# A change to a kernel

A Trainium2 kernel in raw Bass. Each change is traced through the code before it is run; then its result is given, and at the end why.

## The inputs

From the reference program:

~~~python
D_MODEL = 1024
BATCH = 1
SEQ = 2048
DEPTH = 1
GRID_W = 64
CTX_LEN = 256
RET_HEAD_DIM = 128
RET_WIDTH = D_MODEL // 2
RET_HEADS = RET_WIDTH // RET_HEAD_DIM
RET_CHUNK = 128
RET_EPS = 1e-5
ROPE_BASE = 10000.0
RWKV_HEAD_DIM = 64
RWKV_WIDTH = D_MODEL // 2
RWKV_HEADS = RWKV_WIDTH // RWKV_HEAD_DIM
DECAY_LORA = 64
ICLR_LORA = 64
GATE_LORA = 128
RWKV_EPS = 64e-5
N_EXPERTS = 16
EXPERT_FF = 1024
CAPACITY_FACTOR = 2
N_MOD = 6
NORM_EPS = 1e-6
STATE_SIZES = (RET_WIDTH, RET_WIDTH, RWKV_WIDTH, RWKV_WIDTH, DECAY_LORA, ICLR_LORA)
QUERY_SIZES = (RET_WIDTH, RET_WIDTH, RWKV_WIDTH, GATE_LORA, 2 * D_MODEL)
STATE_COLS = sum(STATE_SIZES)
IN_COLS = STATE_COLS + sum(QUERY_SIZES)
SHIFT_STATE_COLS = 2 * RWKV_WIDTH + DECAY_LORA + ICLR_LORA
SHIFT_QUERY_COLS = RWKV_WIDTH + GATE_LORA
SHIFT_COLS = SHIFT_STATE_COLS + SHIFT_QUERY_COLS
kernel_name = 'hybrid_retention_rwkv7_ecmoe_dit_layer'
_drawn_inputs = setup_inputs
def setup_inputs(seed: int = 0) -> dict:
    key = jax.random.key(seed)
    ks = iter(jax.random.split(key, 32))
    f32 = jnp.float32
    def nrm(shape, scale):
        return scale * jax.random.normal(next(ks), shape, f32)
    L, D = DEPTH, D_MODEL
    ret_init = jnp.log(-jnp.log1p(-(2.0 ** (-5.0 - jnp.arange(RET_HEADS, dtype=f32)))))
    return {
        'x': nrm((BATCH, SEQ, D), 1.0),
        'c': nrm((BATCH, D), 1.0),
        'ctx': nrm((BATCH, CTX_LEN, D), 1.0),
        'c_ctx': nrm((D,), 1.0),
        'w_mod': nrm((L, D, N_MOD * D), 0.5 * D ** -0.5),
        'b_mod': nrm((L, N_MOD * D), 0.02),
        'norm_g': 1.0 + nrm((L, 4, D), 0.05),
        'w_in': nrm((L, D, IN_COLS), D ** -0.5),
        'ret_log_decay': ret_init[None, None, :] + nrm((L, 2, RET_HEADS), 0.1),
        'ret_gn_g': 1.0 + nrm((L, RET_WIDTH), 0.05),
        'rwkv_mu': jax.random.uniform(next(ks), (L, 2, SHIFT_COLS), f32, 0.0, 0.5),
        'rwkv_k_k': 0.85 + nrm((L, RWKV_WIDTH), 0.05),
        'rwkv_k_a': 1.0 + nrm((L, RWKV_WIDTH), 0.05),
        'rwkv_r_k': nrm((L, RWKV_WIDTH), 0.1),
        'rwkv_w0': jax.random.uniform(next(ks), (L, 2, RWKV_WIDTH), f32, -6.0, 0.0),
        'rwkv_w2': nrm((L, 2, DECAY_LORA, RWKV_WIDTH), 0.5 * DECAY_LORA ** -0.5),
        'rwkv_a0': nrm((L, 2, RWKV_WIDTH), 0.1),
        'rwkv_a2': nrm((L, 2, ICLR_LORA, RWKV_WIDTH), ICLR_LORA ** -0.5),
        'rwkv_g2': nrm((L, GATE_LORA, RWKV_WIDTH), GATE_LORA ** -0.5),
        'rwkv_ln_g': 1.0 + nrm((L, RWKV_WIDTH), 0.05),
        'rwkv_ln_b': nrm((L, RWKV_WIDTH), 0.02),
        'w_br_ret': nrm((L, RET_WIDTH, D), RET_WIDTH ** -0.5),
        'w_br_rwkv': nrm((L, RWKV_WIDTH, D), RWKV_WIDTH ** -0.5),
        'w_out': nrm((L, D, D), D ** -0.5),
        'w_router': nrm((L, D, N_EXPERTS), D ** -0.5),
        'w_gate': nrm((L, N_EXPERTS, D, EXPERT_FF), D ** -0.5),
        'w_up': nrm((L, N_EXPERTS, D, EXPERT_FF), D ** -0.5),
        'w_down': nrm((L, N_EXPERTS, EXPERT_FF, D), EXPERT_FF ** -0.5),
    }
def setup_inputs(seed=0):
    import zlib
    import numpy as np
    out = dict(_drawn_inputs(seed))
    spreads = {}
    factors = {'rwkv_ln_b': 7.867, 'rwkv_a0': 3.592, 'rwkv_w2': 2.667}
    for name, (base, spread) in spreads.items():
        noise = np.random.default_rng([zlib.crc32(name.encode()), seed]).standard_normal(out[name].shape)
        drawn = base * np.exp(spread * noise) if base else spread * noise
        out[name] = jnp.asarray(drawn.astype(out[name].dtype))
    for name, factor in factors.items():
        out[name] = (out[name] * factor).astype(out[name].dtype)
    return out
~~~

## The kernel

This version passes the check below. Parts that the changes do not touch are left out, as marked.

~~~python
from contextlib import ExitStack
import numpy as np
import concourse.bass as bass
from concourse import mybir
F32 = mybir.dt.float32
F32R = mybir.dt.float32r
BF16 = mybir.dt.bfloat16
F16 = mybir.dt.float16
I32 = mybir.dt.int32
U32 = mybir.dt.uint32
ALU = mybir.AluOpType
ACT = mybir.ActivationFunctionType
AX = mybir.AxisListType
P = 128
D = 1024
KT = D // P
# ... lines 17 to 21 left out
WH, WD = 8, 64
HALF = 512
NE, CAP, FF = 16, 256, 1024
# ... lines 25 to 33 left out
class Room:
# ... lines 35 to 48 left out
    def sb(self, name, shape, dt=F32):
        return self.stack.enter_context(self.nc.sbuf_tensor(f"{self.tag}__{name}", list(shape), dt))
    def ps(self, name, shape, dt=F32):
        return self.stack.enter_context(self.nc.psum_tensor(f"{self.tag}__{name}", list(shape), dt))
    def sem(self, name, start=None):
        self.sems.append((self.nc.alloc_semaphore(f"{self.tag}__{name}"), self.start if start is None else start))
# ... lines 55 to 76 left out
def projection(nc, T):
    EARLY = 2 * D // 256
    with Room(nc, "prj") as room:
        ident = room.sb("ident", [P, P])
# ... lines 81 to 87 left out
        xin = [room.sb(f"xin{u}", [P, D]) for u in range(3)]
        ones, g2 = room.sb("ones", [P, P]), room.sb("g2", [P, HALF])
        mu, par = room.sb("mu", [P, 14, 2]), room.sb("par", [P, 3, 4])
        w_in = [room.sem(f"w_in{u}", start=0) for u in range(3)]
        x_in = [room.sem(f"x_in{u}", start=0) for u in range(3)]
        chan_in = room.sem("chan_in", start=0)
        small = room.sb("small", [P, P])
        early = {n: nc.alloc_semaphore(f"prj__{n}") for n in (
            "zeroed", "const_in", "rows_in", "silu_ok", "turn_ok", "cond_ok", "made", "moved", "added", "mod_ok")}
        early["wm_in"] = [nc.alloc_semaphore(f"prj__wm_in{g}") for g in range(EARLY)]
        project(nc, T, ident, pick, rowmod, scale, biasT, cond, (w, w_in), (xin, x_in), (ones, g2, mu, par, chan_in), (small, gain, early))
def rwkv_chunks(nc, T, hold):
    C, HC, NG, GH, LEV, B = P, 64, 2, 4, 5, 4
    SLABS = 2 * NT
    LAST = SLABS - 1
    with Room(nc, "rwc") as room:
        sb, sem = room.sb, room.sem
        ident = hold["ident"]
        ident2 = sb("ident2", [P, HC])
        ident2b = sb("ident2b", [P, HC], F16)
        ones32 = sb("ones32", [P, 32])
        quad = sb("quad", [P, 2, 4, HC])
        level = sb("level", [P, 2, LEV, HC])
        first = sb("first", [P, 2, HC])
        firstb = sb("firstb", [P, 2, HC], F16)
        scanm = sb("scanm", [P, 4, C])
        w2 = sb("w2", [P, 2, HALF])
        a2 = sb("a2", [P, 2, HALF])
        names = ("kS", "kkn", "kka", "vS", "rS", "rrk")
        ld = [{n: sb(f"{n}{d}", [P, 4, C]) for n in names} for d in range(2)]
        wS = [sb(f"wS{d}", [P, C]) for d in range(2)]
        aS = [sb(f"aS{d}", [P, C]) for d in range(2)]
        sg, L, D, D2, e_bk, e_rho, e_al, av, kd, bb, bon = [sb(n, [P, 4, C]) for n in (
            "sg", "L", "D", "D2", "e_bk", "e_rho", "e_al", "av", "kd", "bb", "bon")]
        AR = [sb(f"AR{u}", [P, 4, 2, C]) for u in range(B)]
        beta, kappa = [sb(n, [P, 4, C]) for n in ("beta", "kappa")]
        BK = [sb(f"BK{u}", [P, WH, 4, HC]) for u in range(B)]
        beta_t, kappa_t, v_t = [[sb(f"{n}{u}", [P, HALF]) for u in range(B)] for n in ("beta_t", "kappa_t", "v_t")]
        ATb, Tb, TTb, Xb, ErH, TTh = [sb(n, [P, NG, GH, HC], F16) for n in ("ATb", "Tb", "TTb", "Xb", "ErH", "TTh")]
        T32, TT32, ImT, Er = [sb(n, [P, NG, GH, HC]) for n in ("T32", "TT32", "ImT", "Er")]
# ... lines 128 to 134 stand in the diff
        dl = [sb(f"dl{d}", [P, 4]) for d in range(2)]
        bo = sb("bo", [P, C])
        XB, TP = [[room.ps(f"{n}{g}", [P, 512]) for g in range(NG)] for n in ("XB", "TP")]
        TTP, EB = [room.ps(n, [P, 512]) for n in ("TTP", "EB")]
        PB = [room.ps(f"PB{t}", [P, 512]) for t in range(2)]
        MB, RB = (XB, TP), (EB, PB[0])
        f4 = lambda b: b[:, :].rearrange("p (h c) -> p h c", h=4)
        h4 = lambda b: b[:, 0:256].rearrange("p (h c) -> p h c", h=4)
        halves = lambda a: a[:, :, :].rearrange("p q (s c) -> p q s c", s=2)
        side = lambda s: slice(HC * s, HC * s + HC)
        part = lambda k, q: slice(256 * k + WD * q, 256 * k + WD * q + WD)
        head = lambda q, e: slice(P * q + WD * e, P * q + WD * e + WD)
        turn_of = lambda j, t: t if j % 2 == 0 else 1 - t
# ... lines 148 to 155 stand in the diff
        S = {n: sem(n) for n in N}
        y_out, b_out = [sem(f"y_out{t}") for t in range(2)], sem("b_out")
        block = room.block()
        NLD = 8
        NCONST = 9
        def at(name, j, k=None):
            return N[name] * j + (N[name] if k is None else k) + START
        def slab_at(j):
            i, d = j // 2, j % 2
            return i * C if d == 0 else (NT + 1 - i) % NT * C
        @block.sync
        def _(sp):
            def low_rank(d):
                for t, m in ((w2, "rwkv_w2"), (a2, "rwkv_a2")):
                    sp.dma_start(t[0:64, d, :], T[m][0, d]).then_inc(low_in[d], 16)
            def low_rank_rows(d):
                sp.wait_ge(low_ok, d + 1 + START)
                for t, b in ((w2, "rwkv_w0"), (a2, "rwkv_a0")):
                    sp.dma_start(t[64:65, d, :], T[b][0, d:d + 1, :]).then_inc(low_in[d], 16)
            def load(j):
                d, c = j % 2, slab_at(j)
                sp.dma_start(wS[d][0:64, :], T["waS"][0:64, ds(c, C)]).then_inc(lws[d], 16)
                sp.dma_start(aS[d][0:64, :], T["waS"][64:128, ds(c, C)]).then_inc(lws[d], 16)
                if j == 0:
                    low_rank(0)
                    low_rank_rows(0)
                    sp.dma_start(scanm[:, :, :], T["scanm"]).then_inc(scan_in, 16)
                for n in names:
                    rows = T[n][:, ds(c, C)].rearrange("(q p) t -> p q t", p=P)
                    if n != "vS":
                        sp.dma_start(ld[d][n][:, :, :], rows).then_inc(lds[d], 16)
                        continue
                    sp.dma_start(ld[d][n][0:HC, :, :], rows[0:HC, :, :]).then_inc(lds[d], 16)
                    for s in range(2):
                        sp.dma_start(ld[d][n][HC:P, :, side(s)], rows[HC:P, :, side(1 - s)]).then_inc(lds[d], 16)
            def store_bonus(j):
                sp.wait_ge(S["bonc"], at("bonc", j))
                sp.dma_start(T["bonus"][j % 2, :, ds(slab_at(j), C)], bo[:, :]).then_inc(b_out, 16)
            def store_rows(j, t):
                s = turn_of(j, t)
                sp.wait_ge(S[f"yc{t}"], at(f"yc{t}", j))
                heads = T["y"][j % 2, ds(slab_at(j) + HC * s, HC), :].rearrange("t (q e c) -> t e q c", q=4, e=2)
                for e in range(2):
                    sp.dma_start(heads[:, e, :, :], yo[t][side(e ^ s), :].rearrange("t (q c) -> t q c", q=4)).then_inc(y_out[t], 16)
            load(0)
            sp.dma_start(ident[:, :], T["ident"]).then_inc(const_in, 16)
            sp.dma_start(ident2[:, :], T["ident2"]).then_inc(const_in, 16)
            sp.dma_start(ones32[:, :], T["head_ones32"]).then_inc(const_in, 16)
            for s in range(2):
                sp.dma_start(first[side(s), :, :], T["first"][0:HC, :, 0:HC]).then_inc(const_in, 16)
                sp.dma_start(quad[side(s), :, :, :], T["quad"][0:HC, :, :, 0:HC]).then_inc(const_in, 16)
                sp.dma_start(level[side(s), :, :, :], T["level"][0:HC, :, 0:LEV, 0:HC]).then_inc(const_in, 16)
# ... lines 208 to 210 left out
            for h in range(SLABS + 3):
                if h + 2 < SLABS:
                    for n in ("am", "kd1", "kd2", "bd", "al", "rho", "bonp", "trm"):
# ... lines 214 to 217 left out
                if exists(h - 3):
                    store_rows(h - 3, 1)
                if exists(h - 2):
# ... lines 221 to 239 left out
        def _(gp):
# ... lines 241 to 248 left out
            for d in range(2):
                gp.memset(Hb[d][:, :, :], 0.0)
# ... lines 251 to 253 left out
            def bonus(j):
                gp.wait_ge(lds[j % 2], 16 * NLD * (j // 2 + 1) + START)
                gp.wait_ge(S["kd2"], at("kd2", j))
                if j:
                    gp.wait_ge(S["bonm"], at("bonm", j - 1))
                gp.tensor_tensor(bon[:, :, :], ld[j % 2]["rrk"][:, :, :], kd[:, :, :], ALU.mult).then_inc(S["bonp"], 1)
            def alpha(j):
                gp.wait_ge(S["eal"], at("eal", j))
                if j >= B:
                    gp.wait_ge(S["rhm1"], at("rhm1", j - B))
# ... lines 264 to 267 left out
            def residue(j, g):
                gp.wait_ge(S["t32"], at("t32", j, g + 1))
                if j:
                    gp.wait_ge(S["ed"], at("ed", j - 1, g + 1))
                gp.tensor_tensor(ImT[:, g, :, :], ident2[:, None, :].to_broadcast([P, GH, HC]), T32[:, g, :, :],
                                 ALU.subtract).then_inc(S["imt"], 1)
            def rounded_inverse(j):
                gp.wait_ge(S["tt32"], at("tt32", j))
                if j:
                    gp.wait_ge(S["gm"], at("gm", j - 1, 2))
# ... lines 278 to 293 left out
        def _(act):
            cp = lambda out, in_, n: act.activation(out, in_, ACT.Copy).then_inc(S[n], 1)
            def decays(j):
                act.wait_ge(S["um"], at("um", j))
# ... lines 298 to 300 left out
            def learning(j):
                act.wait_ge(S["am"], at("am", j))
# ... lines 303 to 323 left out
            def carry(j):
                act.wait_ge(S["fld"], at("fld", j))
                if j >= B:
                    act.wait_ge(S["hup0"], at("hup0", j - B))
                act.activation(F[j % B][:, :, :, :], fl[:, :, :, None].to_broadcast([P, 2, 4, WD]), ACT.Exp, scale=-DEC).then_inc(S["fex"], 1)
            def coupling(j, g):
                act.wait_ge(S["m1d"], at("m1d", j, 2 * g + 2))
                if j:
                    act.wait_ge(S["xm"], at("xm", j - 1))
                cp(ATb[:, g, :, :], BK[j % B][:, GH * g:GH * g + GH, 0, :], "atb")
            def turned(j, k):
                act.wait_ge(S["trm"], at("trm", j, k + 1))
                if j >= B:
                    act.wait_ge(S["sm1"], at("sm1", j - B))
                dst, src = ((v_t, TTP), (beta_t, XB[0]), (kappa_t, XB[1]))[k]
                cp(dst[j % B][:, :], src[:, :], "trc")
            def bonus(j):
                act.wait_ge(S["bonm"], at("bonm", j))
# ... lines 342 to 344 left out
            def copies(l, j):
                for g in range(NG):
                    if l:
                        act.wait_ge(S["tm"], at("tm", j, 2 * (l - 1) + g + 1))
                    else:
                        act.wait_ge(S["t0m"], at("t0m", j, g + 1))
                    cp(Tb[:, g, :, :], h4(TP[g]), "tbc")
                if l:
                    act.wait_ge(S["ttm"], at("ttm", j, l))
# ... lines 354 to 357 left out
            def solved(j, t):
                act.wait_ge(S[f"uum{t}"], at(f"uum{t}", j))
                cp(U[t][:, :], PB[t][:, 0:256], f"uc{t}")
# ... lines 361 to 365 left out
            def inverses(j):
                for g in range(NG):
                    act.wait_ge(S["tm"], at("tm", j, 2 * LEV - 1 + g))
                    if j:
                        act.wait_ge(S["em"], at("em", j - 1, g + 1))
                        act.wait_ge(S["imt"], at("imt", j - 1, g + 1))
                    cp(T32[:, g, :, :], h4(TP[g]), "t32")
                act.wait_ge(S["ttm"], at("ttm", j))
                if j:
                    act.wait_ge(S["gd"], at("gd", j - 1))
# ... lines 376 to 394 left out
            for h in range(SLABS + 2):
                n, inverting, prepare = h + 1, h < SLABS, h + 1 < SLABS
                if exists(h - 2):
# ... lines 398 to 400 left out
                if exists(h - 2):
# ... lines 402 to 408 left out
                if exists(h - 1):
# ... lines 410 to 414 left out
                if exists(h - 2):
                    outputs(h - 2, 1)
                if exists(h - 1):
# ... lines 418 to 426 left out
                if exists(h - 1):
# ... lines 428 to 441 left out
        def _(ve):
            tt = ve.tensor_tensor
# ... lines 444 to 455 left out
            def centred(j):
# ... lines 457 to 460 left out
                tt(halves(D), halves(L), halves(L)[:, :, :, 31:32].to_broadcast([P, 4, 2, HC]), ALU.subtract).then_inc(S["dd"], 1)
            def key2(j):
                ve.wait_ge(S["kd1"], at("kd1", j))
                tt(kd[:, :, :], kd[:, :, :], ld[j % 2]["kS"][:, :, :], ALU.add).then_inc(S["kd2"], 1)
            def exclusive(j):
                ve.wait_ge(S["dd"], at("dd", j))
                tt(D2[:, :, :], D[:, :, :], sg[:, :, :], ALU.subtract).then_inc(S["dd2"], 1)
            def removal(j):
                ve.scalar_tensor_tensor(bb[:, :, :], av[:, :, :], -1.0, ld[j % 2]["kkn"][:, :, :], ALU.mult, ALU.mult).then_inc(S["bd"], 1)
            def carried(j):
# ... lines 471 to 478 left out
                tt(fl[:, 0, :], enter[:, :, s], dl[d][:, :], ALU.add)
                tt(fl[:, 1, :], enter[:, :, o], leave[:, :, s], ALU.add).then_inc(S["fld"], 1)
                ve.wait_ge(S["fld"], at("fld", j))
                ve.tensor_copy(dl[d][:, :], leave[:, :, o]).then_inc(S["dld"], 1)
            def scaled_lower(j):
                ve.wait_ge(S["ebk"], at("ebk", j))
                ve.wait_ge(S["bd"], at("bd", j))
                if j:
                    ve.wait_ge(S["trm"], at("trm", j - 1))
                tt(beta[0:HC, :, :], bb[0:HC, :, :], e_bk[0:HC, :, :], ALU.mult)
            def scaled(j):
                ve.wait_ge(S["kd2"], at("kd2", j))
                for out, rows, signal in ((beta, bb, "betad"), (kappa, kd, "kappad")):
                    if out is kappa:
                        tt(out[0:HC, :, :], rows[0:HC, :, :], e_bk[0:HC, :, :], ALU.mult)
                    for s in range(2):
                        ins = tt(out[HC:P, :, side(s)], rows[HC:P, :, side(1 - s)], e_bk[HC:P, :, side(1 - s)], ALU.mult)
                    ins.then_inc(S[signal], 1)
            def masked(j, z):
                ve.wait_ge(S["m1"], at("m1", j, z + 1))
                if j >= B:
                    ve.wait_ge(S["ym1"], at("ym1", j - B))
                for o in range(2):
                    tt(BK[j % B][:, GH * z + o:GH * z + o + 3:2, :, :].rearrange("p q k c -> p q (k c)"),
                       MB[z][o][:, :].rearrange("p (q m) -> p q m", q=2),
                       quad[:, j % 2, :, :].rearrange("p k c -> p (k c)")[:, None, :].to_broadcast([P, 2, 4 * HC]), ALU.mult).then_inc(S["m1d"], 1)
            def seeds(j, g):
                ve.wait_ge(S["atb"], at("atb", j, g + 1))
                if j:
                    ve.wait_ge(S["ttm"], at("ttm", j - 1))
                tt(Xb[:, g, :, :], ATb[:, g, :, :], firstb[:, j % 2, None, :].to_broadcast([P, GH, HC]), ALU.mult).then_inc(S["xb0"], 1)
                ve.wait_ge(S["xb0"], at("xb0", j, g + 1))
                tt(TTb[:, g, :, :], Xb[:, g, :, :], ident2b[:, None, :].to_broadcast([P, GH, HC]), ALU.add).then_inc(S["tt0"], 1)
            def levels(l, j):
                for g in range(NG):
                    ve.wait_ge(S["xm"], at("xm", j, 2 * l + g + 1))
                    tt(Xb[:, g, :, :], h4(XB[g]), level[:, j % 2, l, None, :].to_broadcast([P, GH, HC]), ALU.mult).then_inc(S["xd"], 1)
            def errors(j, g):
                ve.wait_ge(S["em"], at("em", j, g + 1))
                ve.wait_ge(S["imt"], at("imt", j, g + 1))
                tt(Er[:, g, :, :], h4(RB[g]), ImT[:, g, :, :], ALU.add).then_inc(S["ed"], 1)
            def rounded_error(j, g):
                ve.wait_ge(S["ed"], at("ed", j, g + 1))
                ve.tensor_copy(ErH[:, g, :, :], Er[:, g, :, :]).then_inc(S["erc"], 1)
            def refine(r, j, g):
                ve.wait_ge(S["gm"], at("gm", j, 2 * r + g + 1))
                if r == 1:
                    ve.wait_ge(S["tti"], at("tti", j))
                tt(Gr[j % 2][:, g, :, :], h4(RB[g]), (TTm if r == 1 else TT32)[:, g, :, :], ALU.add).then_inc(S["gd"], 1)
            def state(j, t):
# ... lines 529 to 538 stand in the diff
                part(0)
            ve.wait_ge(zero_ok, 1 + START)
            carried(0)
            scaled_lower(0)
            scaled(0)
            ve.wait_ge(const_in, 16 * NCONST + START)
            ve.wait_ge(copy_ok, 2 + START)
            for z in range(2):
                masked(0, z)
            for g in range(NG):
                seeds(0, g)
            running(1)
            for h in range(SLABS + 2):
                n, inverting, prepare = h + 1, h < SLABS, h + 1 < SLABS
                if inverting:
                    levels(0, h)
                if exists(h - 1):
                    refine(1, h - 1, 0)
                    refine(1, h - 1, 1)
                if prepare:
                    centred(n)
                if inverting:
                    levels(1, h)
                if prepare:
                    exclusive(n)
                if prepare:
                    key1(n)
                    removal(n)
                if inverting:
                    levels(2, h)
                if prepare:
                    key2(n)
                if exists(h - 2) and exists(h):
                    state(h - 2, 1)
                if prepare:
                    scaled_lower(n)
                if inverting:
                    levels(3, h)
                if prepare:
                    scaled(n)
                    carried(n)
# ... lines 580 to 583 left out
                if exists(h - 1):
# ... lines 585 to 598 left out
        def _(pe):
            mm = pe.matmul
            def decays(j):
# ... lines 602 to 607 left out
                for q in range(4):
                    m = mm(f4(PB[1])[:, q, :], w2[:, d, q * P:q * P + P], wS[d][:, :], start=True, stop=True)
                m.then_inc(S["um"], 1)
            def learning(j):
                d = j % 2
                pe.wait_ge(S["sgu"], at("sgu", j))
                for q in range(4):
                    m = mm(f4(PB[1])[:, q, :], a2[:, d, q * P:q * P + P], aS[d][:, :], start=True, stop=True)
                m.then_inc(S["am"], 1)
            def pairs(j, z):
                u = j % B
                if z == 0:
                    for n in ("betad", "kappad", "al", "rho"):
                        pe.wait_ge(S[n], at(n, j))
                    if j:
                        pe.wait_ge(S["xd"], at("xd", j - 1))
                elif j:
                    pe.wait_ge(S["t32"], at("t32", j - 1))
                for q in (2 * z, 2 * z + 1):
                    for k, src in enumerate((beta, kappa)):
                        for e in range(2):
                            for s in range(2):
                                c = 256 * (q % 2) + 128 * k
                                m = mm(MB[z][s][side(e ^ s), c:c + 128].rearrange("p (a c) -> p a c", a=2), src[side(e), q, side(e ^ s)],
                                       AR[u][side(e), q, :, side(s)], start=True, stop=True)
                m.then_inc(S["m1"], 1)
            def turn(j, k):
# ... lines 635 to 638 left out
                else:
                    pe.wait_ge(S["m1d"], at("m1d", j, k))
                dst, src = ((TTP, ld[j % 2]["vS"]), (XB[0], beta), (XB[1], kappa))[k]
                for q in range(4):
                    m = pe.transpose(f4(dst)[:, q, :], src[:, q, :], ident[:, :])
                m.then_inc(S["trm"], 1)
            def bonus(j):
                pe.wait_ge(S["trc"], at("trc", j, 2))
                pe.wait_ge(S["bonp"], at("bonp", j))
                for q in range(4):
                    m = mm(XB[0][32 * q:32 * q + 32, 0:C], ones32[:, :], bon[:, q, :], start=True, stop=True, skip_group_check=True)
                m.then_inc(S["bonm"], 1)
            def inverse_seed(j):
                pe.wait_ge(S["m1d"], at("m1d", j))
                pe.wait_ge(S["trc"], at("trc", j, 1))
                for g in range(NG):
                    pe.wait_ge(S["tt0"], at("tt0", j, g + 1))
                    for h in range(GH):
                        for z in map(side, range(2)):
                            mm(h4(TP[g])[z, h, :], TTb[z, g, h, :], ident2b[z, :], start=(h == 0), stop=False, skip_group_check=True)
                    for z in map(side, range(2)):
                        m = mm(TTP[z, 256 * g:256 * g + 256], ident2b[z, :], TTb[z, g, :, :].rearrange("p h c -> p (h c)"),
                               start=(g == 0), stop=False, skip_group_check=True)
                    m.then_inc(S["t0m"], 1)
            def couple(l, j):
                if l == 0:
                    pe.wait_ge(S["bonc"], at("bonc", j))
                    pe.wait_ge(S["trc"], at("trc", j, 3))
                for g in range(NG):
                    pe.wait_ge(S["tbc"], at("tbc", j, 2 * l + g + 1))
                    for h in range(GH):
                        for z in map(side, range(2)):
                            m = mm(h4(XB[g])[z, h, :], ATb[z, g, h, :], Tb[z, g, h, :], start=True, stop=True)
                    m.then_inc(S["xm"], 1)
            def double(l, j):
                for g in range(NG):
                    pe.wait_ge(S["xd"], at("xd", j, 2 * l + g + 1))
                    if l and g == 0:
                        pe.wait_ge(S["ttc"], at("ttc", j, l))
                    for h in range(GH):
                        for z in map(side, range(2)):
                            m = mm(h4(TP[g])[z, h, :], TTb[z, g, h, :], Xb[z, g, h, :], start=False, stop=l == LEV - 1, skip_group_check=True)
                    m.then_inc(S["tm"], 1)
                    for h in range(GH):
                        c = 256 * g + HC * h
                        for z in map(side, range(2)):
                            m = mm(TTP[z, c:c + HC], Xb[z, g, h, :], TTb[z, g, h, :], start=False, stop=l == LEV - 1, skip_group_check=True)
                m.then_inc(S["ttm"], 1)
# ... lines 687 to 693 stand in the diff
                    for z in map(side, range(2)):
                        m = mm(h4(RB[g])[z, h, :], BK[j % B][z, GH * g + h, 0, :], T32[z, g, h, :], start=True, stop=True)
                m.then_inc(S["em"], 1)
            def refine(r, j, g):
                if r == 0:
                    pe.wait_ge(S["erc"], at("erc", j, g + 1))
                    pe.wait_ge(S["tth"], at("tth", j))
                else:
                    pe.wait_ge(S["gd"], at("gd", j, 2 * (r - 1) + g + 1))
                left, right = (Er, Gr[j % 2]) if r else (ErH, TTh)
                for h in range(GH):
                    for z in map(side, range(2)):
                        m = mm(h4(RB[g])[z, h, :], left[z, g, h, :], right[z, g, h, :], start=True, stop=True)
                m.then_inc(S["gm"], 1)
            def values(j, t):
                u, s = j % B, turn_of(j, t)
                if t == 0:
                    pe.wait_ge(S["gd"], at("gd", j))
                else:
                    pe.wait_ge(S["asg"], at("asg", min(j + 3, LAST)))
                    if j:
                        pe.wait_ge(S["yc1"], at("yc1", j - 1))
                for q in range(4):
                    for k in range(2):
                        for x in range(2):
                            r = side(x)
                            m = mm(PB[t][r, part(k, q)], BK[u][r, 2 * q + s, 2 + k, :], v_t[u][r, head(q, x ^ s)], start=(q == 0 and k == 0), stop=False,
                                   skip_group_check=True)
                m.then_inc(S[f"vm{t}"], 1)
            def from_state(j, t):
                u, s = j % B, turn_of(j, t)
                if t:
                    pe.wait_ge(S["hup0"], at("hup0", j))
                elif j >= 2:
                    pe.wait_ge(S["hup1"], at("hup1", j - 2))
                if s:
                    pe.wait_ge(S[f"vm{t}"], at(f"vm{t}", j))
                for q in range(4):
                    for k in range(2):
                        for e in range(2):
                            m = mm(PB[t][side(e ^ s), part(k, q)], AR[u][side(e), q, k, side(s)], Hb[j % 2][side(e), q, :], start=False, stop=False,
                                   skip_group_check=True)
                m.then_inc(S[f"rhm{t}"], 1)
            def solve(j, t):
                s = turn_of(j, t)
                pe.wait_ge(S[f"rhc{t}"], at(f"rhc{t}", j))
                pe.wait_ge(S["gd"], at("gd", j))
                for q in range(4):
                    n = 2 * q + s
# ... lines 743 to 760 stand in the diff
                pe.wait_ge(S[f"uc{t}"], at(f"uc{t}", j))
                for q in range(4):
                    for r in map(side, range(2)):
                        m = mm(PB[t][r, part(1, q)], BK[u][r, 2 * q + s, 1, :], U[t][r, part(0, q)], start=False, stop=True, skip_group_check=True)
                m.then_inc(S[f"ym{t}"], 1)
            pe.wait_ge(low_in[0], 64 + START)
            pe.wait_ge(low_ok, 1 + START)
            decays(0)
            learning(0)
            pe.wait_ge(const_in, 16 * NCONST + START)
            pe.wait_ge(zero_ok, 1 + START)
            pe.wait_ge(copy_ok, 2 + START)
            for z in range(2):
                pairs(0, z)
            for k in range(3):
                turn(0, k)
            pe.wait_ge(low_in[1], 64 + START)
            pe.wait_ge(low_ok, 2 + START)
            decays(1)
            learning(1)
            bonus(0)
            inverse_seed(0)
            for h in range(SLABS + 2):
                p, n, inverting, prepare = h - 1, h + 1, h < SLABS, h + 1 < SLABS
                if exists(h - 2):
                    values(h - 2, 1)
                    from_state(h - 2, 1)
                if inverting:
                    couple(0, h)
                if exists(p):
                    refine(1, p, 0)
                    refine(1, p, 1)
                if inverting:
# ... lines 794 to 799 stand in the diff
                    values(p, 0)
                if inverting:
                    double(1, h)
                if exists(h - 2) and exists(h):
                    state(h - 2, 1)
                if inverting:
                    couple(2, h)
                if exists(p):
                    from_state(p, 0)
                if inverting:
                    double(2, h)
                if exists(h - 2):
                    outputs(h - 2, 1)
                if inverting:
# ... lines 814 to 819 stand in the diff
                if exists(p):
                    state(p, 0)
                if h + 2 < SLABS:
                    decays(h + 2)
                if inverting:
                    double(4, h)
                if prepare:
                    pairs(n, 0)
                if exists(p):
                    outputs(p, 0)
                if prepare:
                    pairs(n, 1)
                    turn(n, 0)
                if inverting:
                    errors(h, 0)
                if prepare:
                    turn(n, 1)
                    turn(n, 2)
                if inverting:
                    errors(h, 1)
                if prepare:
                    inverse_seed(n)
                if inverting:
                    refine(0, h, 0)
                if h + 2 < SLABS:
                    learning(h + 2)
                if inverting:
                    refine(0, h, 1)
                if prepare:
                    bonus(n)
def rwkv_mix(nc, T, hold, carry):
    NL, W, NB, NM, NS, NG, B = LAT // P, 512, LAT // 512, KT, 4, 4, 3
    UNITS = 2 * NM * NB
    def base(t):
        return 3 * t - 4 if t < 8 else 16 * (t // 4) - 12 + 4 * (t % 4)
    tile_at = {base(t): t for t in range(4, NL)}
    FIRST, LAST = NM, UNITS + 2
    with Room(nc, "mix") as room:
        sb, sem = room.sb, room.sem
        ident, ln, eps = hold["ident"], carry["ln"], sb("eps", [P, 1])
# ... lines 860 to 1190 left out
        def _(pe):
# ... lines 1192 to 1200 left out
            def turn_rows(t):
# ... lines 1202 to 1204 left out
                for q in range(4):
                    m = pe.transpose(yp[:, q, :], yn[t % 2][:, q, :], ident[:, :])
                m.then_inc(y_turned, 1)
            def products(i):
# ... lines 1209 to 1214 left out
                for k in range(4):
                    if n == 0 and m == 0:
                        pe.wait_ge(w_lo, 4 * j + k + 1 + START)
                    mm = product(pe, acc[i % 4][:, :], (wh[:, j, k, c], wl[:, j, k, c]), (yh[j][:, k, :], yl[j][:, k, :]), k == 0, k == 3)
                mm.then_inc(made, 1)
# ... lines 1220 to 1241 left out
def mixing_to_experts(nc, T, hold):
    with Room(nc, "top", start=0) as room:
        top = {n: room.sb(n, shape) for n, shape in (("A", [P, LAT // 8]), ("same", [P, P]), ("before", [P, P]),
                                                     ("blocks", [P, 2 * P]), ("lanes", [P, 5]), ("rep", [P, 4, P]))}
        top["ident"] = hold["ident"]
# ... lines 1247 to 1268 left out
def mixer_output(nc, T, top, hold):
    NL, NW = LAT // P, 6
    with Room(nc, "mxo") as room:
        sb, sem = room.sb, room.sem
        ident, pick = hold["ident"], sb("pick", [P, NE])
# ... lines 1274 to 1277 left out
        m = [hold["spare"][:, :].rearrange("p (k t) -> p k t", k=KT), sb("m1", [P, KT, P])[:, :, :]]
# ... lines 1279 to 1292 left out
        (const_in, wr_in, wr_zero, gg_ok, w_hi, w_lo, m_hi, m_lo, made, sums, rooted, rec, sums2, rooted2, rec2, yg_ok, x1_ok, xs_ok, xh_ok) = [
            sem(n) for n in ("const_in", "wr_in", "wr_zero", "gg_ok", "w_hi", "w_lo", "m_hi", "m_lo", "made", "sums", "rooted", "rec", "sums2",
                             "rooted2", "rec2", "yg_ok", "x1_ok", "xs_ok", "xh_ok")]
# ... lines 1296 to 1458 left out
        def _(pe):
            def products(n, half):
# ... lines 1461 to 1466 left out
                for k in range(KT):
                    mm = product(pe, acc[u][:, c], (mh[u][:, k, :], ml[u][:, k, :]), (wh[:, k, c], wl[:, k, c]), k == 0, k == KT - 1)
                return mm
            def first_products():
                pe.wait_ge(m_lo, 1 + START)
                for k in range(KT):
                    pe.wait_ge(w_lo, k + 1 + START)
                    for half in range(2):
                        c = slice(half * 512, half * 512 + 512)
                        mm = product(pe, acc[0][:, c], (mh[0][:, k, :], ml[0][:, k, :]), (wh[:, k, c], wl[:, k, c]), k == 0, k == KT - 1)
                mm.then_inc(made, 1)
            def turn(n):
# ... lines 1479 to 1481 left out
                for k in range(KT):
                    t = pe.transpose(tp[:, k, :], xh[n % 2][:, k * P:(k + 1) * P], ident[:, :])
                t.then_inc(turned, 1)
            def partial(n):
# ... lines 1486 to 1488 left out
                for k in range(KT):
                    q = k % 4
                    t = pe.matmul(part[32 * q:32 * q + 32, 0:P], wr[:, k, :], hT[:, k, :], start=(k < 4), stop=(k >= 4), skip_group_check=True)
# ... lines 1492 to 1516 left out
            for a in range(2):
                t = pe.transpose(tp[:, a, :], af[:, a, :, :].rearrange("p e s -> p (e s)"), ident[:, :])
            t.then_inc(a_turned, 1)
def choose(nc, T, top, first):
# ... lines 1521 to 1524 left out
    A, bits, ident, same, before, blocks, lanes, rep, slots = [top[n] for n in (
        "A", "bits", "ident", "same", "before", "blocks", "lanes", "rep", "slots")]
    raw, wh, wl, xg, offs, zero = [first[n] for n in ("raw", "wh", "wl", "xg", "offs", "zero")]
    with Room(nc, "cho") as room:
        sb, sem = room.sb, room.sem
# ... lines 1530 to 1664 left out
        def _(pe):
# ... lines 1666 to 1678 left out
            for h in range(2):
                m = pe.transpose(posT[:, h * P:(h + 1) * P], posm[:, h * P:(h + 1) * P], ident[:, :])
            m.then_inc(turned, 1)
            pe.wait_ge(hot_ok, LO + HI + START)
            for g in range(4):
                for h in range(2):
                    for s in range(8):
                        m = pe.matmul(res[:, g, :, :, :].rearrange("p q f l -> p q (f l)"), hot[:, 4 * h:4 * h + 4, :, 8 * g + s].rearrange("p q k -> p (q k)"),
                                      told[:, :, :, 4 * h:4 * h + 4, 8 * g + s].rearrange("p f l q -> p q (f l)"), start=(h == 0 and s == 0), stop=(h == 1 and s == 7),
                                      skip_group_check=True)
# ... lines 1689 to 1693 left out
def experts(nc, T, top, first):
# ... lines 1695 to 1698 left out
    with Room(nc, "exp", start=START) as room:
        sb, sem = room.sb, room.sem
        ident, slots = top["ident"], top["slots"]
# ... lines 1702 to 1789 left out
        def _(pe):
            def turn(t, n):
                pe.wait_ge(x_in[t], n * 16 + 16)
                pe.wait_ge(x_lo, n * 2 + t + START)
                for k in range(KT):
                    m = pe.transpose(tp[:, k, :], xg[t][:, k * P:(k + 1) * P], ident[:, :])
                m.then_inc(turned, 1)
            def turn_hidden(h, n):
                pe.wait_ge(hid_ok, n * 2 + (h + 1) + START)
                pe.wait_ge(h_lo, n * 2 + h + START)
                for m in range(4):
                    for t in range(2):
                        last = pe.transpose(tp[:, 2 * m + t, :], hv[:, t, m * P:(m + 1) * P], ident[:, :])
                last.then_inc(h_turned, 1)
            def token_rows(out, s, t, k0, k1, x_high, x_low):
                c = slice(t * P, (t + 1) * P)
                for k in range(k0, k1):
                    mm = product(pe, out[:, t, :], (x_high[:, k, c], x_low[:, k, c]), (wh[s][:, k, :], wl[s][:, k, :]), k == 0, k == 7)
                return mm
            turn(0, 0)
            pe.wait_ge(x_in[1], 16)
            for k in range(KT):
                m = pe.transpose(tp1[:, k, :], xg[1][:, k * P:(k + 1) * P], ident[:, :])
            m.then_inc(turned, 1)
            def body(u, i, n):
                free = [(hid_ok, n * 2), (rows_ok, n * 2), (rows_ok, n * 2 + 1), (silu_ok, n * 2 + 1), (hid_ok, n * 2 + 1), (silu_ok, n * 2 + 2)]
                for j in range(NC):
# ... lines 1817 to 1819 left out
                    if j < 4:
                        for t in range(2):
                            if j == 0:
                                pe.wait_ge(x_lo, n * 2 + (t + 1) + START)
                            mm = token_rows(a, s, t, 0, 8, xh, xl)
                        mm.then_inc(made, 1)
                        if j == 2:
                            turn_hidden(0, n)
                    elif j == 4:
# ... lines 1829 to 1833 left out
                        for t in range(2):
                            mm = token_rows(a, s, t, 4, 8, hh, hl)
                        mm.then_inc(made, 1)
# ... lines 1837 to 1945 left out
    NL, B, W = LAT // (2 * P), 4, 2
    with Room(nc, "out") as room:
        sb, sem = room.sb, room.sem
# ... lines 1949 to 1955 left out
        eps_ok, gg_ok, sums, rooted, rec, mn_ok, o_ok = [sem(n) for n in (
            "eps_ok", "gg_ok", "sums", "rooted", "rec", "mn_ok", "o_ok")]
# ... lines 1958 to 1963 left out
        both = lambda t: t[:, :, :].rearrange("p s d -> p (s d)")
# ... lines 1965 to 2007 left out
def contract(pe, out, cond, wt):
    for k in range(KT):
        q = k % 4
        m = pe.matmul(out[32 * q:32 * q + 32, 0:256], cond[:, k, :], wt[:, k, :], start=(k < 4), stop=(k >= 4), skip_group_check=True)
    return m
def project(nc, T, ident, pick, rowmod, scale, biasT, cond, weights, tokens, channels, modulation):
# ... lines 2014 to 2017 left out
    S = len(ORDER)
    base = [0] + [len(CTX_TILES) + len(LAT_TILES) * (b - 1) for b in range(1, 5)]
    MU = {"k": 0, "v": 4, "wa": 8, "r": 9, "gd": 13}
    def count(kinds):
        n, out = 0, {}
        for s, (b, row, kind, p, fn) in enumerate(ORDER):
# ... lines 2024 to 2028 left out
    keys_of, quer_of, gate_of, wa_of = count(("k",)), count(("r",)), count(("gd",)), count(("wa",))
    stored_of = {s: (0 if ORDER[s][2] == "gd" else 1) for s in moved_of}
# ... lines 2031 to 2048 left out
    with Room(nc, "fro", start=0) as room:
        sb, sem = room.sb, room.sem
# ... lines 2051 to 2092 left out
        def _(sp):
# ... lines 2094 to 2100 left out
            sp.dma_start(ident[:, :], T["ident"]).then_inc(early["const_in"], 16)
# ... lines 2102 to 2170 left out
                        gp.dma_start(tiled[kind + "S"][p, :, at:at + end - j0], y).then_inc(y_out[i % 4], 16)
# ... lines 2172 to 2203 left out
        def _(act):
# ... lines 2205 to 2249 left out
            def follow(t):
# ... lines 2251 to 2270 left out
                if kind == "gd":
# ... lines 2272 to 2325 left out
        def _(pe):
            def turn(n):
# ... lines 2328 to 2331 left out
                for k in range(KT):
                    t = pe.transpose(turned_in(n)[k // 4][:, k % 4, :], xin[n % 3][:, k * P:(k + 1) * P], ident[:, :])
                t.then_inc(turned, 1)
            def contracted(stat, mov, n):
                m = min(n, 512)
                mm = pe.matmul(rc[:, 0, 0:m], stat, mov[:, 0:m], start=True, stop=True)
                if n > 512:
                    mm = pe.matmul(rc[:, 1, 0:n - 512], stat, mov[:, 512:n], start=True, stop=True)
                mm.then_inc(summed, 1)
# ... lines 2341 to 2347 left out
            pe.transpose(gv[:, 0:P], small[:, :], ident[:, :]).then_inc(early["turn_ok"], 1)
# ... lines 2349 to 2359 left out
            for s in range(S + DRAIN):
                if s < S:
# ... lines 2362 to 2369 left out
                    for k in range(KT):
                        mm = product(pe, acc[s % 3][:, 0:n], (wh[s % 3][:, k, :], wl[s % 3][:, k, :]), (hi[:, k, 0:n], lo[:, k, 0:n]),
                                     k == 0, k == KT - 1)
                    mm.then_inc(made, 1)
# ... lines 2374 to 2401 left out
                if s == last_rows + 3:
                    pe.wait_ge(late_ok, 1)
                    pe.transpose(mt, late[:, :], ident[:, :]).then_inc(late_t, 1)
# ... lines 2405 to 2519 left out
def retention(nc, T, hold, carry):
    C, NB = P, 8
# ... lines 2522 to 2524 left out
    with Room(nc, "ret") as room:
        sb, sem = room.sb, room.sem
        ident = hold["ident"]
# ... lines 2528 to 2539 left out
        kt, Rf, qf, qb, Sm, os, on = [[sb(f"{n}{u}", [P, 4 * C]) for u in range(2)] for n in ("kt", "Rf", "qf", "qb", "Sm", "os", "on")]
# ... lines 2541 to 2845 left out
        def _(pe):
            mm = pe.matmul
            def turn(i):
# ... lines 2849 to 2853 left out
                for h in range(RH):
                    t = pe.transpose(vpa[u][:, h * RD:(h + 1) * RD], vb[b % 2][:, h, (n % 2) * C:(n % 2 + 1) * C], ident[:, :])
# ... lines 2856 to 2864 left out
                for e in range(4):
                    t = pe.transpose(kpa[u][:, e * P:(e + 1) * P], kR[:, e, tile(n)], ident[:, :])
                t.then_inc(k_turned, 1)
            def outer(out, key, n):
                for e in range(4):
                    for j in range(2):
                        h = 2 * (e // 2) + j
                        m = mm(out[64 * j:64 * j + 64, e * P:(e + 1) * P], key[:, e * P + 64 * j:e * P + 64 * j + 64], vt[:, n, h * RD:(h + 1) * RD],
                               start=True, stop=True, skip_group_check=True)
# ... lines 2874 to 2884 left out
            def turn_keys(n):
# ... lines 2886 to 2889 left out
                for e in range(4):
                    t = pe.transpose(kp[n % 2][:, e * P:(e + 1) * P], kR[:, e, tile(n)], ident[:, :])
# ... lines 2892 to 2899 left out
            def scores(n):
# ... lines 2901 to 2906 left out
                for q in range(2):
                    for a in range(2):
                        for j in range(2):
                            r = slice(64 * j, 64 * j + 64)
                            m = mm(s_p[:, j, q * C:(q + 1) * C], kR[r, 2 * q + a, tile(n)], qR[b % 2][r, 2 * q + a, h * C:(h + 1) * C],
                                   start=(a == 0), stop=(a == 1), skip_group_check=True)
                m.then_inc(s_made, 1)
            def outputs(n):
# ... lines 2915 to 2924 left out
                for j in range(2):
                    for q in range(2):
                        mm(out(q, j), Sm[u][:, (2 * j + q) * C:(2 * j + q + 1) * C], vt[:, n, (2 * q + j) * RD:(2 * q + j + 1) * RD],
                           start=(q == 0), stop=False, skip_group_check=True)
                for q in range(2):
                    for a in range(2):
                        for x, st in ((qf[u], Rf[u][:, q * 256:(q + 1) * 256]), (qb[u], Rb[:, n, q, :])):
                            for j in range(2):
                                r = slice(64 * j, 64 * j + 64)
                                m = mm(out(q, j), x[r, (2 * q + a) * C:(2 * q + a + 1) * C], st[r, a * RD:(a + 1) * RD], start=False,
                                       stop=(a == 1 and x is qb[u]), skip_group_check=True)
                m.then_inc(o_made, 1)
            def turn_rows(n):
# ... lines 2938 to 2942 left out
                for h in range(RH):
                    t = pe.transpose(tp[:, h * C:(h + 1) * C], on[n % 2][:, h * RD:(h + 1) * RD], ident[:, :])
# ... lines 2945 to 2962 left out
def tile_order():
# ... lines 2964 to 2966 left out
    turned = ctx[0:4] + [ctx[5], ctx[4], (Z_GD, "gd", 0, ACT.Copy)] + ctx[6:9] + [(Z_R + p, "r", p, ACT.Copy) for p in range(4)]
# ... lines 2968 to 2979 left out
def shape_constants():
    f = np.float32
    out = {"ident": np.eye(P, dtype=f)}
# ... lines 2983 to 3049 left out
def build(nc, arrays):
# ... lines 3051 to 3056 left out
    with Room(nc, "hold", start=0) as room:
        hold = {"tab": room.sb("tab", [P, 4, D]), "spare": room.sb("spare", [P, D]), "ident": room.sb("ident", [P, P]),
# ... lines 3059 to 3080 left out
~~~

## The check

Each version is built for the chip and then run in the instruction-level simulator with its race detector on. The run must end, and the outputs must be finite and agree with the reference within bounds. A version can fail by a data race, a semaphore race, a deadlock, NaN or inf, wrong values, a read of memory that it has not written, or a refusal by the build. The simulator fills memory that was never written with NaN and refuses most reads of bytes that still belong to an earlier tile.

## Change 1, to the kernel above

~~~diff
--- before.py
+++ after.py
@@ -128,7 +128,6 @@
         Gr = [sb(f"Gr{u}", [P, NG, GH, HC]) for u in range(2)]
         R, U, yo = [[sb(f"{n}{t}", [P, 4 * WD]) for t in range(2)] for n in ("R", "U", "yo")]
         TTm = sb("TTm", [P, NG, GH, HC])
-        H = [sb(f"H{d}", [P, 4, WD]) for d in range(2)]
         Hb = [sb(f"Hb{d}", [P, 4, WD]) for d in range(2)]
         fl = sb("fl", [P, 2, 4])
         F = [sb(f"F{u}", [P, 2, 4, WD]) for u in range(B)]
@@ -148,8 +147,8 @@
         exists = lambda j: 0 <= j < SLABS
         const_in, scan_in, low_ok, zero_ok, copy_ok = [sem(n) for n in ("const_in", "scan_in", "low_ok", "zero_ok", "copy_ok")]
         lds, lws, low_in = [[sem(f"{n}{d}") for d in range(2)] for n in ("lds", "lws", "low_in")]
-        N = dict(um=1, am=1, m1=2, trm=3, bonm=1, t0m=2, xm=2 * LEV, tm=2 * LEV, ttm=LEV, em=2, gm=4, vm0=1, vm1=1, rhm0=1, rhm1=1, uum0=1, uum1=1, ym0=1, ym1=1, sm0=1, sm1=1,
-                 m1d=4, xb0=2, tt0=2, xd=2 * LEV, ed=2, erc=2, gd=4, hadd0=1, hadd1=1, hup0=1, hup1=1,
+        N = dict(um=1, am=1, m1=2, trm=3, bonm=1, t0m=2, xm=2 * LEV, tm=2 * LEV, ttm=LEV, em=2, gm=4, vm0=1, vm1=1, rhm0=1, rhm1=1, uum0=1, uum1=1, ym0=1, ym1=1, sm0=1, sm1=1, km0=1, km1=1,
+                 m1d=4, xb0=2, tt0=2, xd=2 * LEV, ed=2, erc=2, gd=4, hup0=1, hup1=1,
                  scan=1, kd1=1, dd=1, kd2=1, dd2=1, bd=1, fld=1, dld=1, betad=1, kappad=1,
                  atb=2, tbc=2 * LEV, ttc=LEV - 1, t32=2, tt32=1, sgu=1, asg=1, eal=1, erho=1, ebk=1, fex=1, trc=3, bonc=1,
                  rhc0=1, rhc1=1, uc0=1, uc1=1, yc0=1, yc1=1, al=1, rho=1, bonp=1, imt=2, tth=1, tti=1)
@@ -529,10 +528,8 @@
                 d = j % 2
                 u, k = (j, 1) if t == 0 else (j + 2, 0)
                 ve.wait_ge(S[f"sm{t}"], at(f"sm{t}", j))
-                tt(H[d][:, :, :], EB[:, 0:256].rearrange("p (q c) -> p q c", q=4), Hb[d][:, :, :], ALU.add).then_inc(S[f"hadd{t}"], 1)
                 ve.wait_ge(S["fex"], at("fex", u))
-                ve.wait_ge(S[f"hadd{t}"], at(f"hadd{t}", j))
-                tt(Hb[d][:, :, :], H[d][:, :, :], F[u % B][:, k, :, :], ALU.mult).then_inc(S[f"hup{t}"], 1)
+                tt(Hb[d][:, :, :], EB[:, 0:256].rearrange("p (q c) -> p q c", q=4), F[u % B][:, k, :, :], ALU.mult).then_inc(S[f"hup{t}"], 1)
             ve.wait_ge(scan_in, 16 + START)
             running(0)
             for part in (key1, centred, key2, exclusive, removal):
@@ -687,7 +684,7 @@
             def errors(j, g):
                 pe.wait_ge(S["t32"], at("t32", j, g + 1))
                 if g == 0 and j:
-                    pe.wait_ge(S["hadd0"], at("hadd0", j - 1))
+                    pe.wait_ge(S["hup0"], at("hup0", j - 1))
                 if g == 1 and j:
                     pe.wait_ge(S["yc0"], at("yc0", j - 1))
                 for h in range(GH):
@@ -743,18 +740,24 @@
                     for r in map(side, range(2)):
                         m = mm(PB[t][r, part(0, q)], Gr[j % 2][r, n // GH, n % GH, :], R[t][r, part(0, q)], start=False, stop=True, skip_group_check=True)
                 m.then_inc(S[f"uum{t}"], 1)
+            def kept_state(j, t):
+                pe.wait_ge(S["gd"], at("gd", j + t))
+                if t == 0 and exists(j - 1) and exists(j + 1):
+                    pe.wait_ge(S["hup1"], at("hup1", j - 1))
+                for r in map(side, range(2)):
+                    m = mm(EB[r, 0:256], ident[r, r], Hb[j % 2][r, :, :].rearrange("p q c -> p (q c)"), start=True, stop=False, skip_group_check=True)
+                m.then_inc(S[f"km{t}"], 1)
             def state(j, t):
                 u, s = j % B, turn_of(j, t)
                 pe.wait_ge(S[f"uc{t}"], at(f"uc{t}", j))
-                pe.wait_ge(S["gd"], at("gd", j + t))
-                if t == 0 and exists(j - 1) and exists(j + 1):
-                    pe.wait_ge(S["hadd1"], at("hadd1", j - 1))
+                if s:
+                    pe.wait_ge(S[f"km{t}"], at(f"km{t}", j))
                 for key, val in ((kappa_t[u], v_t[u]), (beta_t[u], U[t])):
                     for q in range(4):
                         for e in range(2):
                             r = side(e ^ s)
                             m = mm(EB[side(e), part(0, q)], key[r, head(q, e)], val[r, part(0, q) if val is U[t] else head(q, e)],
-                                   start=(val is not U[t] and q == 0), stop=val is U[t], skip_group_check=True)
+                                   start=False, stop=val is U[t], skip_group_check=True)
                 m.then_inc(S[f"sm{t}"], 1)
             def outputs(j, t):
                 u, s = j % B, turn_of(j, t)
@@ -794,6 +797,8 @@
                     double(0, h)
                 if exists(h - 2):
                     solve(h - 2, 1)
+                    if exists(h):
+                        kept_state(h - 2, 1)
                 if inverting:
                     couple(1, h)
                 if exists(p):
@@ -814,6 +819,7 @@
                     couple(3, h)
                 if exists(p):
                     solve(p, 0)
+                    kept_state(p, 0)
                 if inverting:
                     double(3, h)
                     couple(4, h)
~~~

### Trace

1. Hunks in order.
 - SBUF `H[0..1]` ([128,4,64] fp32) is dropped.
 - Table `N` loses `hadd0/hadd1` and gains `km0/km1`, so the semaphore count is level.
 - Vector `state` becomes one op: EB columns 0:256 times `F[u % B][:, k]` into `Hb[d]`, signalling `hup{t}`.
 - `errors` group 0 waits `hup0` of j-1 instead of `hadd0`.
 - Tensor gains `kept_state`: identity times `Hb[j % 2]` into EB[r, 0:256] with `start=True`. The `gd` wait and the t=0 cross-slab wait move there, the latter now on `hup1`.
 - `state` waits `km{t}` when `s` is 1, and all its matmuls use `start=False`.
 - Calls are added after `solve(h-2,1)` if `exists(h)`, and after `solve(p,0)`.

2. Algebra. Before: H = EB + Hb, then Hb = H*F. After: EB starts as I*Hb, the kappa/v and beta/U products are added, then Hb = EB*F. For r = side(1), `ident[r, r]` is rows 64:128, columns 64:128, a 64x64 identity. The output EB[64:128, 0:256] matches Hb rows 64:128. The `p q c -> p (q c)` order puts q at columns 64q, which is `part(0, q)`. The old add paired the same elements, so the values agree up to fp32 rounding.

3. Accumulation bits. Does every state matmul land on set bits? The Trainium skill's PSUM page says `first_mm` clears the whole bank over the written quadrants, then sets the written columns. The r=0 write clears and sets quadrants 0 and 1; r=1 does quadrants 2 and 3. Neither clears the other's. Columns 0..255 are all set. State writes columns 0..255 in both `side(e)` halves, so each adds. The old `start` at q == 0 is gone from `state`, so nothing clears the seed.

4. Does anything else write EB between seed and state? For t=1 the order is `kept_state(h-2,1)`, `couple(1,h)` (XB), `values(p,0)` (PB[0]), `double(1,h)` (TP, TTP), `state(h-2,1)`. For t=0 it is `kept_state(p,0)`, `double(3,h)`, `couple(4,h)`, `state(p,0)`. `RB[0]` is EB, but `refine` and `errors` lie outside both windows. The seed survives.

5. Is EB free when the seed overwrites it? At h=1, `refine(1,0,0)` writes EB; `kept_state(0,0)` waits all 4 `gd` of slab 0, so Vector has read it. At h=2, `refine(1,1,0)` writes EB; `kept_state(0,1)` waits `gd` of slab 0+1 = 1, complete. Then `state(0,1)` fills EB, and `kept_state(1,0)` has `exists(0)` and `exists(2)`, so it waits `hup1` of slab 0, signalled by the instruction that reads EB. A middle trip h has the same order with h-2 and h-1. At h=SLABS, `exists(h)` is false: there is no t=1 seed or state, and `kept_state(LAST,0)` needs only `gd` of LAST because `refine(1,LAST,0)` was EB's last user. The condition `exists(j + 1)` is false there, so no missing `hup1` is awaited.

6. Does `errors(h,0)` still wait for the EB read? The only EB read in Vector `state` now signals `hup0`, which is what it waits for, at count h. `errors(0,0)` has j=0 and no prior state.

7. Is `Hb` current for the seed? For t=1, `from_state(j,1)` earlier on the Tensor queue waited `hup0` of j. For t=0 and j>=2, `from_state(j,0)` waited `hup1` of j-2. Slabs 0 and 1 read the memset `Hb`; Tensor waited `zero_ok` before the loop. The signal belonging to that memset is in lines left out, but `from_state(0,0)` read the same bytes at the same stage. `ident` is covered by the `const_in` wait and was already used by `turn(0,0)`.

8. Can Vector overwrite `Hb` while the seed still reads it? Vector waits `sm{t}`, attached to the last state matmul, later than both seed matmuls. The skill's TensorE page says matmuls start and end in program order, also across tiles. Closed for s=0 too, where no `km` wait is made.

9. Row tiles. The PSUM page warns that different row tiles writing one bank x quadrant collide. Seed: row half r into output half r. State: row `side(e ^ s)` into `side(e)`. At s=0 these match per quadrant. At s=1 (slab 0 t=1, slab 1 t=0) they cross, and `if s:` waits `km{t}` of that slab, which the second seed matmul signals; its first is done in order. Going into the seed, EB's last writer is either `refine`, uncrossed and covered by `gd`, or a state already consumed through `hup1`. No collision.

10. Semaphore counts. `km0` gets one increment per slab, 0..LAST; slab 1 waits 2+START. `km1` gets one for 0..LAST-2, without gaps, since the call requires `exists(h)` exactly as `state(h-2,1)` does. Slab 0 waits 1+START, slab 2 waits 3+START. One incrementer, in order: no alternative increments can meet a wait.

11. Deadlock, first moved wait. `kept_state(h-2,1)` waits `gd(p)` before `couple(1,h)`. Vector issues `levels(0,h)`, both refinements of p, then `levels(1,h)`. Tensor has already issued `couple(0,h)` and `refine(1,p,0..1)`. The other input is `tti(p)`, whose producer is left out. Vector already needed it before `levels(1,h)`, which is the Vector consumer of `couple(1,h)`. The only other printed wait on `xm` is `coupling` for a next slab. No printed edge makes `tti(p)` need the delayed couple.

12. Deadlock, second. `kept_state(p,0)` waits `hup1(h-2)` before `double(3,h)`. Vector's `state(h-2,1)` sits after `levels(2,h)` and `key2(n)` and before `levels(3,h)`; its `sm1` comes from a Tensor state issued after `double(1,h)`. It also needs `fex` of slab h, as before. `double(3,h)` itself needs `xd` of `levels(3,h)`, later on Vector's queue than `hup1(h-2)`. The new wait therefore demands nothing that the next Tensor call did not demand.

13. Third: `errors(h,0)` now also depends on `fex(h-1)`. Vector already blocks on `fex` right after the old add. For slabs >= 2 that `fex` was consumed one trip earlier by state t=1. Slabs 0 and 1 depend on where ACT calls `carry`, which is left out. `carried(0)` precedes the loop and `carried(1)` is in trip 0, while the states come in trips 1 and 2, and `carry` needs only `fld` there. No cycle is visible.

14. Vector self-hazards. The removed `hadd` wait guarded H, now gone. Successive writes of `Hb[d]` are separated: `hup0(j)` is awaited by `from_state(j,1)`, which precedes `sm1(j)`. F is rewritten only after `hup0(j-4)`; its k=0 half was read at `hup1(j-6)`, earlier on Vector.

15. Legality. Seed: fp32 stationary [64,64], fp32 moving [64,256] in SBUF, 1 KiB of one PSUM bank, start partitions 0 and 64. Vector: one PSUM input and one SBUF input, output to SBUF. SBUF use shrinks. No printed line uses `H` or `hadd` any more.

16. Forecast: no fault found. The riskiest new access is the seed write to EB beside Vector's reads of it and beside crossed row tiles; it is closed by `pe.wait_ge(S["gd"], at("gd", j + t))`, the `hup1` wait and the `km{t}` wait. Residual doubt is in the left-out ACT and GpSimd call order.

Verdict before the run: it passes the check (chance of passing: 91 in 100).

### Result

The version passed the check. It also gave the right result on a Trainium2 chip.

## Why change 1 passed

A near version failed with a data race:

~~~text
PsumBankConflict: PSUM bank conflict (core 0): PE WRITE(rwc__EB) and the earlier PE WRITE(rwc__EB) both use PSUM bank 5, partitions 0-31, and nothing orders them: the earlier instruction is PE instruction #6285 and engine PE is only synchronized with PE instructions through #6236. PSUM collision: two Tensor Engine matmuls from different row tiles (stationary operands at SBUF partitions 0 and 64, tiling mode 64x64) write the same PSUM bank quadrant (partitions 0-63 and 0-63) without ordering. The PE array runs different row tiles of one tiling mode concurrently; on trn2 this is NRT error 1004 (PSUM_COLLISION) at 4 or more fp32 columns per matmul and silently wrong sums at 1-2 columns.
[cut]
~~~

From that version to this one:

~~~diff
--- before.py
+++ after.py
@@ -148,5 +148,5 @@
         const_in, scan_in, low_ok, zero_ok, copy_ok = [sem(n) for n in ("const_in", "scan_in", "low_ok", "zero_ok", "copy_ok")]
         lds, lws, low_in = [[sem(f"{n}{d}") for d in range(2)] for n in ("lds", "lws", "low_in")]
-        N = dict(um=1, am=1, m1=2, trm=3, bonm=1, t0m=2, xm=2 * LEV, tm=2 * LEV, ttm=LEV, em=2, gm=4, vm0=1, vm1=1, rhm0=1, rhm1=1, uum0=1, uum1=1, ym0=1, ym1=1, sm0=1, sm1=1,
+        N = dict(um=1, am=1, m1=2, trm=3, bonm=1, t0m=2, xm=2 * LEV, tm=2 * LEV, ttm=LEV, em=2, gm=4, vm0=1, vm1=1, rhm0=1, rhm1=1, uum0=1, uum1=1, ym0=1, ym1=1, sm0=1, sm1=1, km0=1, km1=1,
                  m1d=4, xb0=2, tt0=2, xd=2 * LEV, ed=2, erc=2, gd=4, hup0=1, hup1=1,
                  scan=1, kd1=1, dd=1, kd2=1, dd2=1, bd=1, fld=1, dld=1, betad=1, kappad=1,
@@ -741,12 +741,16 @@
                         m = mm(PB[t][r, part(0, q)], Gr[j % 2][r, n // GH, n % GH, :], R[t][r, part(0, q)], start=False, stop=True, skip_group_check=True)
                 m.then_inc(S[f"uum{t}"], 1)
-            def state(j, t):
-                u, s = j % B, turn_of(j, t)
-                pe.wait_ge(S[f"uc{t}"], at(f"uc{t}", j))
+            def kept_state(j, t):
                 pe.wait_ge(S["gd"], at("gd", j + t))
                 if t == 0 and exists(j - 1) and exists(j + 1):
                     pe.wait_ge(S["hup1"], at("hup1", j - 1))
                 for r in map(side, range(2)):
-                    mm(EB[r, 0:256], ident[r, r], Hb[j % 2][r, :, :].rearrange("p q c -> p (q c)"), start=True, stop=False, skip_group_check=True)
+                    m = mm(EB[r, 0:256], ident[r, r], Hb[j % 2][r, :, :].rearrange("p q c -> p (q c)"), start=True, stop=False, skip_group_check=True)
+                m.then_inc(S[f"km{t}"], 1)
+            def state(j, t):
+                u, s = j % B, turn_of(j, t)
+                pe.wait_ge(S[f"uc{t}"], at(f"uc{t}", j))
+                if s:
+                    pe.wait_ge(S[f"km{t}"], at(f"km{t}", j))
                 for key, val in ((kappa_t[u], v_t[u]), (beta_t[u], U[t])):
                     for q in range(4):
@@ -794,4 +798,6 @@
                 if exists(h - 2):
                     solve(h - 2, 1)
+                    if exists(h):
+                        kept_state(h - 2, 1)
                 if inverting:
                     couple(1, h)
@@ -814,4 +820,5 @@
                 if exists(p):
                     solve(p, 0)
+                    kept_state(p, 0)
                 if inverting:
                     double(3, h)
~~~

The easiest place to break was EB's rows 0 to 63 when `s` is 1. The seed writes them from row tile 0 (`EB[r, 0:256], ident[r, r]`). The state matmuls with `r = side(e ^ s)` write the same rows from partitions 64 to 127, and the other half crosses in the same way. The deciding rule, stated by the PSUM skill page and the message, is that two row tiles of one tiling mode may not write one bank and quadrant unordered. Program order does not supply that order.

In the near version the seed stood inside `state`, directly before those matmuls, with no wait between them. Its message names two PE writes of EB, stationary operands at partitions 0 and 64, and synchronization only through #6236, before #6285. The pair is likely the seed and a first crossed kappa product.

Here the last seed matmul signals `km{t}`, and `if s:` waits for it. Matmuls complete in order, so the first seed matmul is covered too. At `s` equal to 0 each half keeps its own row tile and needs no wait. Before the seed, `gd` covers `refine`, and `hup1` covers the previous state and Vector's read of it. The early calls put other matmuls between seed and wait, none of which writes EB.

The trace in hindsight. The forecast was right. Step 9 decided it: it found that the row tiles cross only at `s` equal to 1 and tied the order to `km{t}`, the wait whose absence the near version's message shows. Steps 3 and 5 closed the seed's bits and EB's reuse. Steps 11 and 13 leaned on left-out lines, the producer of `tti` and ACT's call of `carry`; the pass settles that no deadlock arises there in the simulator, and the chip run also ended with the right result. Step 7 left the signal behind the memset of `Hb` unseen; the clean race check settles it.

To carry over. When an addend moves from Vector into a PSUM accumulation as an identity matmul, compare the stationary operand's start partition with that of each later matmul into the same bank and quadrant. Where the row tiles differ and the tiling mode is the same, look for a semaphore wait or an explicit drain between them, since order on the Tensor queue is not enough.
